# Four-layer sequence trunk: retention, convolution and stick-breaking attention with feed-forward blocks

A Trainium2 kernel in Tile, and a series of changes to it. Each change is traced through the code, then its result is given.

The kernel carries 256 tokens of width 1024 through four layers, whose mixer is chosen by `i % NM`, and keeps the residual in the tiles `x0` to `x3`. Weights arrive in chunks of two units; `unit` splits each into a high and a low F32R tile, and the matmuls add the partial products in PSUM tiles of one bank each, from the pools `acc` and `mis` with four slots each. In `stick`, each block of four heads gets three `mis` tiles: `logits` writes scores as keys by queries, `soft` forms a softplus on ScalarE and VectorE, `weights` adds suffix sums onto the same banks and takes `Exp`, and `mix` multiplies by the values. Inside `stick` the PE order is the order of the steps in `SB_ORDER`, while the other engines are scheduled from tile accesses. A tile takes its slot at its first write and frees it after its last access, and the waits between engines follow from those accesses.

## The inputs

The reference program's inputs, by name, type and shape:

~~~text
x: float32 [1, 256, 1024]
norm_mix: float32 [4, 1024]
norm_ffn: float32 [4, 1024]
ret_w_in: float32 [2, 1024, 6144]
ret_q_norm: float32 [2, 256]
ret_k_norm: float32 [2, 256]
ret_gn_w: float32 [2, 2048]
ret_gn_b: float32 [2, 2048]
ret_w_out: float32 [2, 2048, 1024]
conv_pw1_w: float32 [1, 1024, 2048]
conv_pw1_b: float32 [1, 2048]
conv_dw_w: float32 [1, 31, 1024]
conv_dw_b: float32 [1, 1024]
conv_ln_w: float32 [1, 1024]
conv_ln_b: float32 [1, 1024]
conv_pw2_w: float32 [1, 1024, 1024]
conv_pw2_b: float32 [1, 1024]
sb_w_in: float32 [1, 1024, 3072]
sb_q_norm: float32 [1, 64]
sb_k_norm: float32 [1, 64]
sb_w_out: float32 [1, 1024, 1024]
ffn_w1: float32 [4, 1024, 4096]
ffn_w2: float32 [4, 4096, 1024]
final_norm: float32 [1024]
~~~

## The kernel

This version passes the check below. Parts that the changes do not touch are left out, as marked.

~~~python
import numpy as np
from contextlib import ExitStack
import concourse.bass as bass
import concourse.tile as tile
from concourse import mybir
from concourse._compat import with_exitstack
F32 = mybir.dt.float32
F32R = mybir.dt.float32r
I32 = mybir.dt.int32
AF = mybir.ActivationFunctionType
ALU = mybir.AluOpType
AX = mybir.AxisListType
P = 128
D = 1024
S = 256
DFF = 4096
DEPTH = 4
NM = 3
RH = 4
DK = 256
DV = 512
CH = 64
CW = 31
SH = 16
DH = 64
EPS = 1e-6
DST = 6
SB_ORDER = (
    "p00 p01 r p02 p03 p10 n0 p11 p12 p13 t0 p20 n1 l0 s0 p21 w02 p22 p23 n2 w00 t1 p30 l1 p31 p32 s1"
    " w01 w12 p33 w10 t2 w11 v00 n3 l2 s2 v01 w22 v02 v03 t3 w20 v10 l3 v11 s3 w32 w21 v12 v13 w31 w30"
    " m0 m1",
    "m2 m3",
)
TP = dict(
    pe2=42, pe3=0.0, pe5=4.4, po1=5.8, po1s=0.5, dv0=15.2, dv0s=1.05, po4=40.0, dv6=52.4,
    po5=64.8, dv5=80.5, sum1=38.7, sha=43.5, shb=44.0, shc=52.5, st1=55.1, fi0=50.0, st0=56.4,
    fi2=64.2, st2=71, fi4=71.4, st4=75.6, fi6=77.81, fi3=80.43, st6=80.2, st3=86.12, fi5=84.2,
    st5=95.3,
)
PE5, DV5 = 6, 7
MANUAL = {mybir.EngineType.DVE, mybir.EngineType.PE, mybir.EngineType.Pool, mybir.EngineType.Activation}
NEG = -1e30
def _b_pair(name, l, c0, nkb):
    return [(name, l, "b", kb, c0) for kb in range(nkb)]
def _plan():
    u = []
    for i in range(DEPTH):
        kind, j = i % NM, i // NM
        if kind == 0:
            for h in range(RH):
                u += _b_pair("ret_w_in", j, h * DK, 2)
                u += _b_pair("ret_w_in", j, D + h * DK, 2)
            for h in range(RH):
                u += [("ret_w_in", j, "a", kb, 2 * D + h * DV) for kb in range(4)]
            for h in range(RH):
# ... lines 56 to 68 left out
        else:
            for b in range(4):
                u += [("sb_w_in", j, "qk", kb, b * 256) for kb in range(4)]
            for c in range(2):
                u += [("sb_w_in", j, "a", kb, 2 * D + c * 512) for kb in range(4)]
# ... lines 74 to 81 left out
PLAN = _plan()
NUNIT = len(PLAN)
UPC = 2
NCHUNK = NUNIT // UPC
def _pack_weights(inp):
    out = np.empty((NCHUNK, P, UPC * 1024), np.float32)
    for n, (name, l, kind, kb, c0) in enumerate(PLAN):
        w = inp[name][l]
        nk, nc_ = (4, 256) if kind == "b" else (2, 512)
        blk = w[kb * nk * P : (kb + 1) * nk * P]
        if kind == "qk":
            blk = np.concatenate([blk[:, c0 : c0 + 256], blk[:, D + c0 : D + c0 + 256]], axis=1)
        else:
            blk = blk[:, c0 : c0 + nc_]
        o = out[n // UPC, :, (n % UPC) * 1024 : (n % UPC + 1) * 1024]
        o.reshape(P, nk, nc_)[...] = blk.reshape(nk, P, nc_).transpose(1, 0, 2)
    return out
def _param_cols():
    off, cols = 0, {}
    def add(key, n):
        nonlocal off
        cols[key] = off
        off += n
    add("norm_mix", DEPTH * 8)
    add("norm_ffn", DEPTH * 8)
    add("final", 8)
    for j in range(2):
        add(("rq", j), 2)
        add(("rk", j), 2)
        add(("gw", j), 16)
        add(("gb", j), 16)
    add("pw1b", 16)
    add("dww", 8 * CW)
    add("dwb", 8)
    add("lnw", 8)
    add("lnb", 8)
    add("pw2b", 8)
    add("sqe", 1)
    add("sqo", 1)
    add("sk", 1)
    return cols, off
PCOL, NPCOL = _param_cols()
NP0 = 2 * DEPTH * 8
def _pack_params(inp):
    out = np.zeros((P, NPCOL), np.float32)
    def put(key, vec):
        v = vec.reshape(-1, P).T
        out[:, PCOL[key] : PCOL[key] + v.shape[1]] = v
    put("norm_mix", inp["norm_mix"])
    put("norm_ffn", inp["norm_ffn"])
    put("final", inp["final_norm"])
    for j in range(2):
        put(("rq", j), inp["ret_q_norm"][j])
        put(("rk", j), inp["ret_k_norm"][j])
        put(("gw", j), inp["ret_gn_w"][j])
        put(("gb", j), inp["ret_gn_b"][j])
    put("pw1b", inp["conv_pw1_b"][0])
    dw = inp["conv_dw_w"][0]
    for t in range(8):
        out[:, PCOL["dww"] + t * CW : PCOL["dww"] + (t + 1) * CW] = dw[:, t * P : (t + 1) * P].T
    put("dwb", inp["conv_dw_b"][0])
    put("lnw", inp["conv_ln_w"][0])
    put("lnb", inp["conv_ln_b"][0])
    put("pw2b", inp["conv_pw2_b"][0])
    out[:DH, PCOL["sqe"]] = inp["sb_q_norm"][0]
    out[DH:, PCOL["sqo"]] = inp["sb_q_norm"][0]
    out[:DH, PCOL["sk"]] = inp["sb_k_norm"][0]
    out[DH:, PCOL["sk"]] = inp["sb_k_norm"][0]
    return out
def _const_cols():
    off, cols = 0, {}
    for key, n in [
        ("id", P), ("neg", P), ("U", P), ("m1", P), ("sc", 4), ("o32", 32), ("sel", 4),
        ("cos", S), ("sin", S), ("D", RH * 384),
    ]:
        cols[key] = off
        off += n
    return cols, off
CCOL, NCCOL = _const_cols()
def _consts():
    out = np.zeros((P, NCCOL), np.float32)
    def put(key, a):
        out[:, CCOL[key] : CCOL[key] + a.shape[1]] = a
    r = np.arange(P)
    put("id", np.eye(P))
    put("neg", np.where(r[:, None] >= r[None, :], NEG, 0.0))
    put("U", np.where(r[:, None] >= r[None, :], -1.0, 0.0))
    put("m1", np.full((P, P), -1.0))
    put("o32", np.full((P, 32), 1 / DK))
    put("sel", (r[:, None] // 32 == np.arange(4)[None, :]) / 32)
    put("sc", np.tile(np.array([[1 / 1024, 1 / 512, 1 / 256, 1 / 128]]), (P, 1)))
# ... lines 173 to 177 left out
    t = np.arange(S)
    key, tok = t[:, None], t[None, :]
    same = key // CH == tok // CH
    for h in range(RH):
        lg = np.log(1.0 - 2.0 ** (-5.0 - h))
        m = np.where(same, np.exp(lg * np.abs(tok - key)), np.where(key < tok, np.exp(lg * (tok - key)), 0.0))
        out[:, CCOL["D"] + h * 384 : CCOL["D"] + h * 384 + 256] = m[:P]
        out[:, CCOL["D"] + h * 384 + 256 : CCOL["D"] + (h + 1) * 384] = m[P:, P:]
    return out
def v3(ap, a, b):
    return ap.rearrange("p (a b) -> p a b", a=a, b=b)
class Trunk:
    def __init__(self, ctx, tc, xT, w, prm, cst, out):
        self.tc, self.nc = tc, tc.nc
        self.w_d, self.out_d, self.x_d = w, out, xT
        pool = lambda name, bufs, **k: ctx.enter_context(tc.tile_pool(name=name, bufs=bufs, **k))
        self.cp = pool("cp", 1)
        self.raw = pool("raw", 3)
        self.wp = pool("wp", 5)
        self.zp = pool("zp", 1)
        self.big = pool("big", 36)
        self.t2 = pool("t2", 10)
        self.colp = pool("colp", 3)
        self.bc = pool("bc", 2)
        self.prp = pool("prp", 3)
        self.acc_p = pool("acc", 4, space=bass.MemoryType.PSUM)
        self.mis_p = pool("mis", 4, space=bass.MemoryType.PSUM)
        self.n = 0
        self.un = 0
        self.rawt = None
        nc = self.nc
        self.prm0 = self.cp.tile([P, NP0], F32, name="prm0", tag="prm0")
        self.prm = self.cp.tile([P, NPCOL - NP0], F32, name="prm", tag="prm")
        self.cst = self.cp.tile([P, NCCOL], F32, name="cst", tag="cst")
        self.rawt = self.raw.tile([P, UPC * 1024], F32, name="raw0", tag="raw")
        self.ones = self.cp.tile([P, 512], mybir.dt.bfloat16, name="ones", tag="ones")
# ... lines 214 to 216 left out
        for p in range(4):
            t = self.cp.tile([P, 512], F32, name=f"x{p}", tag=f"x{p}")
            nc.sync.dma_start(t, xT[:, p * 512 : (p + 1) * 512])
            self.x.append(t)
            if p == 0:
                nc.sync.dma_start(self.prm0, prm[:, :NP0])
            s = slice(p * 512, (p + 1) * 512)
            nc.sync.dma_start(self.rawt[:, s], w[0][:, s])
        self.raw1 = self.raw.tile([P, UPC * 1024], F32, name="raw1", tag="raw")
# ... lines 226 to 230 left out
        self.cst_d = cst
        self.id = self.c("id", P)
    def warm(self, n):
        ps = self.mis()
        for _ in range(n):
            self.tc.keep_in_program_order(
                self.nc.tensor.matmul(ps, self.ones[:, :P], self.ones, start=True, stop=True, skip_group_check=True)
            )
    def nm(self, s):
        self.n += 1
        return f"{s}_{self.n}"
    def c(self, key, n, o=0):
        return self.cst[:, CCOL[key] + o : CCOL[key] + o + n]
    def p(self, key, o=0, n=1):
        a = PCOL[key] + o
        return self.prm0[:, a : a + n] if a < NP0 else self.prm[:, a - NP0 : a - NP0 + n]
    def sc(self, k):
        return self.c("sc", 1, {1024: 0, 512: 1, 256: 2, 128: 3}[k])
    def acc(self):
        return self.acc_p.tile([P, 512], F32, name=self.nm("acc"), tag="acc")
    def mis(self):
        return self.mis_p.tile([P, 512], F32, name=self.nm("mis"), tag="mis")
    def bigt(self, dt=F32):
        return self.big.tile([P, 512], dt, name=self.nm("big"), tag="big")
    def tmp(self, n=512, dt=F32):
        return self.t2.tile([P, 512], dt, name=self.nm("t2"), tag="t2")[:, :n]
    def col(self, n, tag):
        return self.colp.tile([P, n], F32, name=self.nm(tag), tag=tag)
    def unit(self, key):
        nc = self.nc
        assert PLAN[self.un] == key, (PLAN[self.un], key)
        o = self.un % UPC
        if o == 0 and self.un:
            self.rawt = self.raw1
            if self.un > UPC:
                self.rawt = self.raw.tile([P, UPC * 1024], F32, name=self.nm("raw"), tag="raw")
# ... lines 267 to 275 left out
        hi = self.wp.tile([P, 1024], F32R, name=self.nm("wh"), tag="wh")
        lo = self.wp.tile([P, 1024], F32R, name=self.nm("wl"), tag="wl")
        n = 512 if self.un < UPC else 1024
        for i in range(0, 1024, n):
            s = slice(i, i + n)
            nc.scalar.copy(hi[:, s], src[:, s])
            nc.vector.tensor_sub(lo[:, s], src[:, s], hi[:, s])
        self.un += 1
        return hi, lo
    def table(self, name):
        self.tc.keep_in_program_order(self.nc.scalar.preload_act_table_set(name))
    def split(self, src, eng="act"):
        nc = self.nc
        o = self.bigt(F32R)
        (nc.scalar.copy if eng == "act" else nc.vector.tensor_copy)(o[:, :S], src)
        nc.vector.tensor_sub(o[:, S:], src, o[:, :S])
        return o
    def rsqrt(self, m, n, tag):
# ... lines 294 to 306 left out
        return y
    def colsum(self, dst, src, sc, start=True, stop=True):
        return self.nc.tensor.matmul(dst, src, sc, start=start, stop=stop, skip_group_check=True)
    def bcast(self, cols, tag, bufs=2):
        nc = self.nc
        ps = self.mis()
        for t in range(2):
            nc.tensor.matmul(
                ps[:, t * P : (t + 1) * P], cols[:, t : t + 1].to_broadcast([P, P]), self.id, start=True, stop=True
            )
        b = self.bc.tile([P, S], F32, name=self.nm(tag), tag=tag, bufs=bufs)
        nc.scalar.copy(b, ps[:, :S])
        return b
    def b2(self, b):
        return b.unsqueeze(1).to_broadcast([P, 2, S])
    def norm_begin(self):
        self.z = [None] * 8
        self.sq = None
    def norm_pair(self, p, wkey, wo, sq=True):
        nc = self.nc
        x = self.x[p]
        if wkey is not None:
            for j in range(2):
                s = slice(j * S, (j + 1) * S)
                wc = self.p(wkey, wo + 2 * p + j)
                z = self.zp.tile([P, 512], F32R, name=self.nm("z"), tag=f"z{2 * p + j}")
                nc.scalar.activation(out=z[:, :S], in_=x[:, s], func=AF.Copy, scale=wc)
                nc.vector.scalar_tensor_tensor(
                    out=z[:, S:], in0=x[:, s], scalar=wc, in1=z[:, :S], op0=ALU.mult, op1=ALU.subtract
                )
                self.z[2 * p + j] = z
        if sq:
            self.norm_sq(p)
    def norm_sq(self, p):
        nc = self.nc
        q = self.tmp()
        nc.scalar.activation(out=q, in_=self.x[p], func=AF.Square)
        if self.sq is None:
            self.sq = q
        else:
            a = self.tmp()
            (nc.vector if p == 3 and self.quick else nc.gpsimd).tensor_add(a, self.sq, q)
            self.sq = a
    def norm_r(self, halves=True):
        nc = self.nc
        sq, n = self.sq, 2
        if halves:
            sq, n = self.tmp(S), 1
            nc.gpsimd.tensor_add(sq, self.sq[:, :S], self.sq[:, S:])
        ps = self.mis()
        for t in range(2):
            for j in range(n):
                self.colsum(ps[:, t : t + 1], sq[:, j * S + t * P : j * S + (t + 1) * P], self.sc(1024), j == 0, j == n - 1)
        m = self.col(2, "rm")
        nc.vector.tensor_scalar(out=m, in0=ps[:, :2], scalar1=EPS, scalar2=None, op0=ALU.add)
# ... lines 362 to 364 left out
    def zs(self, k):
        return self.z[k]
    def mm_b(self, ps, w, acts, k0, first, last, before=None):
        nc = self.nc
        wh, wl = v3(w[0], 4, 256), v3(w[1], 4, 256)
        for kk in range(4):
            if before is not None:
# ... lines 372 to 374 left out
            for m in range(2):
                o = ps[:, m * S : (m + 1) * S]
                cs = slice(m * P, (m + 1) * P)
                st = first and kk == 0 and m == 0
                en = last and kk == 3
                kw = dict(skip_group_check=True)
                nc.tensor.matmul(o, wh[:, kk, cs], ah, start=st, stop=False, **kw)
                nc.tensor.matmul(o, wh[:, kk, cs], al, start=False, stop=False, **kw)
                nc.tensor.matmul(o, wl[:, kk, cs], ah, start=False, stop=en, **kw)
    def mm_n(self, ps, w, acts, k0, first, last, ms):
        nc = self.nc
        wh, wl = v3(w[0], 4, 256), v3(w[1], 4, 256)
        kw = dict(skip_group_check=True)
        for kk in range(4):
            a = acts(k0 + kk)
            for m in ms:
                o = ps[m][:, :S]
                cs = slice(m * P, (m + 1) * P)
                nc.tensor.matmul(o, wh[:, kk, cs], a[:, :S], start=first and kk == 0, stop=False, **kw)
                nc.tensor.matmul(o, wh[:, kk, cs], a[:, S:], start=False, stop=False, **kw)
                nc.tensor.matmul(o, wl[:, kk, cs], a[:, :S], start=False, stop=last and kk == 3, **kw)
    def mm_w(self, ps, w, acts, k0, first, last):
        nc = self.nc
        wh, wl = v3(w[0], 4, 256), v3(w[1], 4, 256)
        kw = dict(skip_group_check=True)
        for kk in range(4):
            a = acts(k0 + kk)
            for m in range(2):
                cs = slice(m * P, (m + 1) * P)
                nc.tensor.matmul(ps[m], wh[:, kk, cs], a, start=first and kk == 0, stop=False, **kw)
                nc.tensor.matmul(ps[m][:, :S], wl[:, kk, cs], a[:, :S], start=False, stop=last and kk == 3, **kw)
    def pair_b(self, name, l, c0, acts, nkb=2):
        ps = self.acc()
        for kb in range(nkb):
            w = self.unit((name, l, "b", kb, c0))
            self.mm_b(ps, w, acts, kb * 4, kb == 0, kb == nkb - 1)
        return ps
    def pair_w(self, name, l, c0, acts, nkb=2):
        nc = self.nc
        ps = [self.acc(), self.acc()]
        for kb in range(nkb):
            w = self.unit((name, l, "b", kb, c0))
            self.mm_w(ps, w, acts, kb * 4, kb == 0, kb == nkb - 1)
        o = self.tmp()
        for m in range(2):
            s = slice(m * S, (m + 1) * S)
            nc.scalar.copy(o[:, s], ps[m][:, S:])
            nc.vector.tensor_add(o[:, s], ps[m][:, :S], o[:, s])
        return o
    def res_pairs(self, name, l, acts, nkb, group, evac, before=None):
        for g in range(4 // group):
            ps = [self.acc() for _ in range(group)]
            for kb in range(nkb):
                if before is not None:
                    before(kb)
                for p in range(group):
                    w = self.unit((name, l, "b", kb, (g * group + p) * 256))
                    self.mm_b(ps[p], w, acts, kb * 4, kb == 0, kb == nkb - 1)
                    if kb == nkb - 1:
                        evac(g * group + p, ps[p])
# ... lines 435 to 495 left out
    def final_sum(self, q, m):
        for t in range(2):
            self.tc.keep_in_program_order(self.colsum(
                self.fst[:, t : t + 1], q[:, m * S + t * P : m * S + (t + 1) * P], self.sc(1024), False, m == 1
            ))
    def turn(self, p, xw, js=(0, 1), ts=(1, 0)):
        nc = self.nc
        for j in js:
            for t in ts:
                c = (p % 2) * S + j * P
                self.tc.keep_in_program_order(
                    nc.tensor.transpose(self.rows[t][:, c : c + P], xw[:, j * S + t * P : j * S + (t + 1) * P], self.id)
                )
# ... lines 509 to 556 left out
    def retention(self, j, nxt):
# ... lines 558 to 657 left out
        for h in range(RH):
# ... lines 659 to 685 left out
            G = self.col(2, "G")
# ... lines 687 to 697 left out
            for e in range(2):
# ... lines 699 to 701 left out
                for f in range(2):
                    cc = h * 4 + e * 2 + f
                    s = slice(f * S, (f + 1) * S)
                    nc.scalar.activation(
                        out=a[:, s], in_=u[:, s], func=AF.Identity,
                        scale=self.p(("gw", j), cc), bias=self.p(("gb", j), cc),
                    )
                pr = self.tmp()
                nc.vector.tensor_mul(pr, a, sg[e])
                y += [self.split(pr[:, :S], "dve"), self.split(pr[:, S:], "dve")]
        self.out_proj("ret_w_out", j, y, 4, 2, nxt)
    def out_proj(self, name, l, y, nkb, group, nxt, bias=None, before=None):
# ... lines 714 to 716 left out
        def evac(p, ps):
            x = self.x[p]
            if bias is None:
                nc.vector.tensor_add(x, ps, x)
            else:
                for f in range(2):
                    s = slice(f * S, (f + 1) * S)
                    nc.vector.scalar_tensor_tensor(
                        out=x[:, s], in0=ps[:, s], scalar=self.p(bias, 2 * p + f), in1=x[:, s],
                        op0=ALU.add, op1=ALU.add,
                    )
            self.norm_pair(p, *nxt)
        self.res_pairs(name, l, acts, nkb, group, evac, before)
    def mm_a(self, ps, w, kb):
        nc = self.nc
        wh, wl = v3(w[0], 2, 512), v3(w[1], 2, 512)
        for kk in range(2):
            k = kb * 2 + kk
            z = self.zs(k)
            zh, zl = z[:, :S], z[:, S:]
            for t in range(2):
                s = slice(t * P, (t + 1) * P)
                nc.tensor.matmul(ps[t], zh[:, s], wh[:, kk], start=k == 0, stop=False, skip_group_check=True)
                nc.tensor.matmul(ps[t], zh[:, s], wl[:, kk], start=False, stop=False, skip_group_check=True)
                nc.tensor.matmul(ps[t], zl[:, s], wh[:, kk], start=False, stop=k == 7, skip_group_check=True)
    def conv(self, j, nxt):
        nc = self.nc
# ... lines 744 to 748 left out
        for i in range(0, len(todo), 4):
            d = self.bigt()
            grp = todo[i : i + 4]
            while grp:
# ... lines 753 to 755 left out
                nc.gpsimd.tensor_mul(
                    v3(d[:, o : o + n * P], n, P), self.id.unsqueeze(1).to_broadcast([P, n, P]),
                    self.p("dww", t * CW + w, n).unsqueeze(2).to_broadcast([P, n, P]),
                )
                for e in range(n):
                    dgs[t, w + e] = d[:, o + e * P : o + (e + 1) * P]
                grp = grp[n:]
        def gate_in(p, pg):
            u, sg = self.tmp(), self.tmp()
            nc.vector.tensor_mul(v3(u, 2, S), v3(pg, 2, S), self.b2(rb))
            for f in range(2):
                s = slice(f * S, (f + 1) * S)
                nc.scalar.activation(out=sg[:, s], in_=u[:, s], func=AF.Sigmoid, bias=self.p("pw1b", 8 + 2 * p + f))
            return sg
        def glu(p, pa, sg):
            va = self.tmp()
            nc.vector.tensor_mul(v3(va, 2, S), v3(pa, 2, S), self.b2(rb))
            for f in range(2):
                s = slice(f * S, (f + 1) * S)
                o = self.bigt()
                nc.gpsimd.memset(o[:, : CW - 1], 0.0)
                nc.vector.scalar_tensor_tensor(
                    out=o[:, CW - 1 : CW - 1 + S], in0=va[:, s], scalar=self.p("pw1b", 2 * p + f), in1=sg[:, s],
                    op0=ALU.add, op1=ALU.mult,
                )
                hc.append(o)
        with self.tc.manual_schedule(engines={mybir.EngineType.PE, mybir.EngineType.DVE}):
            w = [self.unit(("conv_pw1_w", j, "b", kb, c)) for c in (D, 0) for kb in range(2)]
            pg, pa = self.acc(), self.acc()
            self.mm_b(pg, w[0], self.zs, 0, True, False)
            self.mm_b(pg, w[1], self.zs, 4, False, True, lambda kk: self.norm_r(False) if kk == 3 else None)
            self.mm_b(pa, w[2], self.zs, 0, True, False)
            rb = self.bcast(self.r, "rb")
            sg = gate_in(0, pg)
            self.mm_b(pa, w[3], self.zs, 4, False, True)
            glu(0, pa, sg)
        for p in range(1, 4):
# ... lines 793 to 798 left out
        db = lambda t: self.p("dwb", t)
        kw = dict(skip_group_check=True)
        cc = [self.bigt() for _ in range(8)]
        halves = lambda t: (t()[:, :S], t()[:, :S])
        r0, r1, r4, r5 = halves(self.mis), halves(self.bigt), halves(self.bigt), halves(self.bigt)
        r6, r7, pb2, pb3 = self.acc()[:, :S], self.acc()[:, :S], self.acc(), self.acc()
        pb2, pb3, pb5 = pb2[:, :S], pb3[:, :S], pb2[:, S:]
        def tap_dve(t, w, a, first=False, bias=False):
            if bias:
                nc.vector.tensor_scalar(
                    out=a, in0=tap(t, w), scalar1=wc(t, w), scalar2=db(t), op0=ALU.mult, op1=ALU.add
                )
            elif first:
                nc.vector.tensor_scalar(out=a, in0=tap(t, w), scalar1=wc(t, w), scalar2=None, op0=ALU.mult)
            else:
                nc.vector.scalar_tensor_tensor(out=a, in0=tap(t, w), scalar=wc(t, w), in1=a, op0=ALU.mult, op1=ALU.add)
        def tap_pool(t, w, a, first=False, bias=False):
            pr = a if first else self.prp.tile([P, S], F32, name=self.nm("pr"), tag="pr")
            if bias:
                nc.scalar.activation(out=pr, in_=tap(t, w), func=AF.Identity, scale=wc(t, w), bias=db(t))
            else:
                nc.scalar.activation(out=pr, in_=tap(t, w), func=AF.Copy, scale=wc(t, w))
            if not first:
                nc.gpsimd.tensor_add(a, a, pr)
        def tap_pe(t, w, o, first, last):
            nc.tensor.matmul(o, dgs[t, w], tap(t, w), start=first, stop=last, **kw)
        L = {"n": 0}
        def stats(d):
            nc.scalar.activation(out=cc[d][:, S:], in_=cc[d][:, :S], func=AF.Square)
            n = L["n"]
            L["n"] += 1
            for t in range(2):
                for e in range(2):
                    i = t * 2 + e
                    self.colsum(
                        L["st"][:, i : i + 1], cc[d][:, e * S + t * P : e * S + (t + 1) * P], self.sc(1024),
                        n == 0 and i == 0, n == 7,
                    )
        def sum_1():
            nc.gpsimd.tensor_add(cc[1][:, :S], r1[0], r1[1])
        def shift_a():
            L["ps"] = self.mis()
            for t in range(2):
                self.colsum(L["ps"][:, t : t + 1], cc[1][:, t * P : (t + 1) * P], self.sc(128))
        def shift_b():
            s0 = self.col(2, "lns")
            nc.vector.tensor_copy(s0, L["ps"][:, :2])
            L["s"] = self.bcast(s0, "Gb")
            L["st"] = self.mis()
        def shift_c():
            nc.gpsimd.tensor_sub(cc[1][:, :S], cc[1][:, :S], L["s"])
        def fin(d, a, b):
            c = cc[d][:, :S]
            if b is None:
                nc.vector.tensor_sub(c, a, L["s"])
            else:
                e = nc.gpsimd if d == 4 else nc.vector
                e.tensor_sub(c, a, L["s"])
                e.tensor_add(c, c, b)
        def fin_pe(d, o):
            nc.vector.scalar_tensor_tensor(
                out=cc[d][:, :S], in0=o, scalar=db(d), in1=L["s"], op0=ALU.add, op1=ALU.subtract
            )
        def fin_5():
            nc.gpsimd.tensor_sub(r5[0], r5[0], L["s"])
            nc.gpsimd.tensor_add(r5[0], r5[0], r5[1])
            c = cc[5][:, :S]
            nc.vector.tensor_add(c, pb5, c)
            nc.vector.tensor_add(c, c, r5[0])
# ... lines 868 to 870 left out
        NP = CW - PE5
        tpe = {}
        for n, (t, w) in enumerate(todo):
            tpe[t, w] = TP["pe2"] + 0.432 * n + (TP["pe3"] if n >= CW else 0) + (TP["pe5"] if n >= 2 * CW else 0)
        for w in range(CW):
# ... lines 876 to 907 left out
        with self.tc.manual_schedule(engines=MANUAL):
            for _, _, f, a in sorted(ev, key=lambda x: x[:2]):
                f(*a)
            st = L["st"]
        sv = self.col(4, "lnv")
        nc.vector.tensor_copy(sv, st[:, :4])
        mean, msq = v3(sv, 2, 2)[:, :, 0], v3(sv, 2, 2)[:, :, 1]
        mc, m2, m = self.col(2, "lnc"), self.col(2, "lnm2"), self.col(2, "lnm")
        nc.vector.tensor_copy(mc, mean)
        self.warm(2)
        mb = self.bcast(mc, "lnb", 1)
        self.warm(2)
        nc.vector.tensor_mul(m2, mean, mean)
        nc.vector.scalar_tensor_tensor(out=m, in0=msq, scalar=EPS, in1=m2, op0=ALU.add, op1=ALU.subtract)
        rs = self.rsqrt(m, 2, "v")
        for d in range(8):
            nc.gpsimd.tensor_sub(cc[d][:, :S], cc[d][:, :S], mb)
        rsb = self.bcast(rs, "lnr", 1)
        self.warm(9)
        y = []
        for p in range(4):
            for f in range(2):
                d = 2 * p + f
                u, yp = self.tmp(S), self.tmp(S)
                nc.vector.tensor_mul(u, cc[d][:, :S], rsb)
                nc.scalar.activation(out=yp, in_=u, func=AF.Silu, scale=self.p("lnw", d), bias=self.p("lnb", d))
                y.append(self.split(yp, "act" if d % 2 else "dve"))
        self.out_proj("conv_pw2_w", j, y, 2, 4, nxt, bias="pw2b")
    def stick(self, j, nxt):
        nc = self.nc
        self.table("natural_log_exp_and_others")
        kw = dict(skip_group_check=True)
        Ur, m1r, idr, negr = (self.cp.tile([P, P], F32R, name=f"{k}r", tag=f"{k}r") for k in ("U", "m1", "id", "neg"))
        for t, key in ((Ur, "U"), (m1r, "m1"), (idr, "id"), (negr, "neg")):
            nc.vector.tensor_copy(t, self.c(key, P))
        G = {}
        def proj(b, kb):
            if kb == 0:
                G["p", b] = self.acc(), self.acc()
            w = self.unit(("sb_w_in", j, "qk", kb, b * 256))
            self.mm_a(G["p", b], w, kb)
        def rnorm():
            self.norm_r(False)
            G["r64"], G["rr"] = self.col(2, "r64"), self.col(4, "rr")
            nc.vector.tensor_scalar(out=G["r64"], in0=self.r2, scalar1=1.0 / DH, scalar2=None, op0=ALU.mult)
            rr = v3(G["rr"], 2, 2)
            nc.vector.tensor_scalar(out=rr[:, :, 0], in0=self.r, scalar1=DH ** -0.5, scalar2=None, op0=ALU.mult)
            nc.vector.tensor_copy(rr[:, :, 1], self.r)
        def norm(b):
            pss = G["p", b]
            m = self.col(16, "qkm")
            for t in range(2):
                sq = self.tmp()
                nc.scalar.activation(out=sq, in_=pss[t], func=AF.Square)
                ss = self.col(8, f"sbs{t}")
                nc.vector.tensor_reduce(out=ss, in_=v3(sq, 8, DH), op=ALU.add, axis=AX.X)
                nc.vector.tensor_scalar(
                    out=m[:, t * 8 : t * 8 + 8], in0=ss, scalar1=G["r64"][:, t : t + 1], scalar2=EPS,
                    op0=ALU.mult, op1=ALU.add,
                )
            rs = self.rsqrt(m, 16, "qk")
            f = self.col(16, "sbf")
            nc.vector.tensor_mul(v3(f, 4, 4), v3(rs, 4, 4), G["rr"].unsqueeze(2).to_broadcast([P, 4, 4]))
            for t in range(2):
                sc = self.tmp()
                nc.vector.tensor_mul(
                    v3(sc, 8, DH), v3(pss[t], 8, DH), f[:, t * 8 : t * 8 + 8].unsqueeze(2).to_broadcast([P, 8, DH])
                )
                G["sc", b, t] = sc
        def trans(b):
            for isk in range(2):
                pt = self.mis()
                for pr in range(2):
                    for t in range(2):
                        nc.tensor.transpose(
                            pt[:, pr * S + t * P : pr * S + (t + 1) * P],
                            G["sc", b, t][:, isk * S + pr * P : isk * S + (pr + 1) * P], self.id,
                        )
                if isk:
                    G["k", b] = self.bigt()
                    nc.scalar.activation(out=G["k", b], in_=pt, func=AF.Copy, scale=self.p("sk"))
                else:
                    G["q", b] = self.bigt(), self.bigt()
                    for e, g in enumerate(("sqe", "sqo")):
                        nc.scalar.activation(out=G["q", b][e], in_=pt, func=AF.Copy, scale=self.p(g))
        def logits(b):
            z2, z0, z1 = self.mis(), self.mis(), self.mis()
            zb = G["z", b] = [z0, z1, z2]
            kT, qT = G["k", b], G["q", b]
            for h in range(4):
                pr, e = divmod(h, 2)
                nc.tensor.matmul(
                    zb[2][:, h * P : (h + 1) * P], kT[:, pr * S + P : (pr + 1) * S],
                    qT[e][:, pr * S + P : (pr + 1) * S], start=h == 0, stop=False, **kw,
                )
            nc.tensor.matmul(v3(zb[2], 4, P), idr, negr.unsqueeze(1).to_broadcast([P, 4, P]), start=False, stop=True, **kw)
            for pr in range(2):
                for e in range(2):
                    nc.tensor.matmul(
                        zb[pr][:, e * S : (e + 1) * S], kT[:, pr * S : pr * S + P],
                        qT[e][:, pr * S : (pr + 1) * S], start=e == 0, stop=False, **kw,
                    )
                nc.tensor.matmul(
                    v3(zb[pr], 2, S)[:, :, :P], idr, negr.unsqueeze(1).to_broadcast([P, 2, P]),
                    start=False, stop=True, **kw,
                )
        def soft(b):
            zb = G["z", b]
            for i in (2, 0, 1):
                ab, ex, ln, l = self.tmp(), self.tmp(), self.tmp(), self.tmp()
                nc.scalar.activation(out=ab, in_=zb[i], func=AF.Abs)
                nc.scalar.activation(out=ex, in_=ab, func=AF.Exp, scale=-1.0)
                nc.scalar.activation(out=ln, in_=ex, func=AF.Ln, bias=1.0)
                nc.vector.scalar_tensor_tensor(out=l, in0=zb[i], scalar=0.0, in1=ln, op0=ALU.max, op1=ALU.add)
                lh, ll = self.bigt(F32R), self.bigt(F32R)
                nc.vector.tensor_copy(lh, l)
                nc.vector.tensor_sub(ll, l, lh)
                G["l", b, i] = lh, ll
        def weights(b, i):
            zb = G["z", b]
            for x in G["l", b, i]:
                nc.tensor.matmul(zb[i], Ur, x, start=False, stop=True, **kw)
            if i < 2:
                o = v3(zb[i], 2, S)[:, :, P:]
                for x in G["l", b, 2]:
                    nc.tensor.matmul(o, m1r, v3(x[:, i * S : (i + 1) * S], 2, P), start=False, stop=True, **kw)
            G["A", b, i] = self.bigt()
            nc.scalar.activation(out=G["A", b, i], in_=zb[i], func=AF.Exp)
        def values(cb, kb):
            if kb == 0:
                G["pv", cb] = self.acc(), self.acc()
            pv = G["pv", cb]
            w = self.unit(("sb_w_in", j, "a", kb, 2 * D + cb * 512))
            self.mm_a(pv, w, kb)
            if kb == 3:
                for t in range(2):
                    G["v", cb, t] = self.bigt()
                    nc.scalar.activation(out=G["v", cb, t], in_=pv[t], func=AF.Copy, scale=self.r[:, t : t + 1])
        def mix(b):
            A = [G["A", b, i] for i in range(3)]
            yb = self.mis()
            for h in range(4):
                pr, e = divmod(h, 2)
                hd = b * 4 + h
                vs = slice((hd % 8) * DH, (hd % 8 + 1) * DH)
                o = yb[e * DH : (e + 1) * DH, pr * S : (pr + 1) * S]
                nc.tensor.matmul(
                    o, G["v", hd // 8, 0][:, vs], A[pr][:, e * S : (e + 1) * S], start=True, stop=False, **kw
                )
                nc.tensor.matmul(
                    o[:, P:], G["v", hd // 8, 1][:, vs], A[2][:, h * P : (h + 1) * P], start=False, stop=True, **kw
                )
            G["y"] += [self.split(yb[:, :S]), self.split(yb[:, S:])]
        G["y"] = []
        table = {
            "p": proj, "r": rnorm, "n": norm, "t": trans, "l": logits, "s": soft, "w": weights, "v": values, "m": mix
        }
        def go(steps):
            for step in steps.split():
                table[step[0]](*(int(c) for c in step[1:]))
        def between(kb):
            if kb == 1:
                go(SB_ORDER[1])
        with self.tc.manual_schedule(engines={mybir.EngineType.PE}):
            go(SB_ORDER[0])
            self.out_proj("sb_w_out", j, G["y"], 2, 4, nxt, before=between)
    def run(self):
        self.epsc = self.cp.tile([P, 1], F32, name="epsc", tag="epsc")
        self.table("silu_and_others")
        self.quick = False
        self.norm_begin()
        for p in range(4):
            self.norm_pair(p, "norm_mix", 0, False)
        for i in range(DEPTH):
            kind, j = i % NM, i // NM
# ... lines 1083 to 1087 left out
@with_exitstack
def trunk_kernel(ctx: ExitStack, tc: tile.TileContext, *args):
    Trunk(ctx, tc, *args).run()
def kernel(**inputs):
    import concourse.bacc as _bacc
    from concourse.bass_utils import run_bass_kernel_spmd as _run
    inp = {k: np.asarray(a) for k, a in inputs.items()}
    xT = np.ascontiguousarray(inp["x"][0].T.reshape(8, P, S).transpose(1, 0, 2).reshape(P, 8 * S))
    arrays = {
        "in_x": xT,
        "in_w": _pack_weights(inp),
        "in_prm": _pack_params(inp),
        "in_cst": _consts(),
    }
    nc = _bacc.Bacc("TRN2", target_bir_lowering=False, num_devices=1)
    args = [
        nc.dram_tensor(n, a.shape, mybir.dt.from_np(a.dtype), kind="ExternalInput").ap() for n, a in arrays.items()
    ]
    args.append(nc.dram_tensor("out_0", (S, D), F32, kind="ExternalOutput").ap())
    with tile.TileContext(nc, schedule_with_timeline_sim=True) as tc:
        trunk_kernel(tc, *args)
    r = _run(nc, [arrays], core_ids=[0])
# ... lines 1110 to 1112 left out
~~~

## The check

Each version is built for the chip and then run in the instruction-level simulator with its race detector on. The run must end, and the outputs must be finite and agree with the reference within bounds. A version can fail by a data race (a PSUM bank conflict among them), a semaphore race, a deadlock, NaN or inf, wrong values, a read of memory that it has not written, or a refusal by the build. The simulator fills memory that was never written with NaN and refuses most reads of bytes that still belong to an earlier tile. Tile gives a tile its slot at its first write; tiles of one tag take their slots in the order in which the code first writes them, while other ready work may be reordered; a deadlock over slots is found when the kernel is built.

## Change 1, to the kernel above

~~~diff
--- before.py
+++ after.py
@@ -1052,10 +1052,10 @@
                 vs = slice((hd % 8) * DH, (hd % 8 + 1) * DH)
                 o = yb[e * DH : (e + 1) * DH, pr * S : (pr + 1) * S]
                 nc.tensor.matmul(
-                    o, G["v", hd // 8, 0][:, vs], A[pr][:, e * S : (e + 1) * S], start=True, stop=False, **kw
+                    o, G["v", hd // 8, 0][:, vs], A[e][:, pr * S : (pr + 1) * S], start=True, stop=False, **kw
                 )
                 nc.tensor.matmul(
-                    o[:, P:], G["v", hd // 8, 1][:, vs], A[2][:, h * P : (h + 1) * P], start=False, stop=True, **kw
+                    o[:, P:], G["v", hd // 8, 1][:, vs], A[2][:, (2 * e + pr) * P : (2 * e + pr + 1) * P], start=False, stop=True, **kw
                 )
             G["y"] += [self.split(yb[:, :S]), self.split(yb[:, S:])]
         G["y"] = []
~~~

In `mix`, the change reads each head's weights from `A[e]` at column `pr * S`, and its second-key-block weights from `A[2]` at `(2 * e + pr) * P`; `logits` and `weights` stay as printed. Two things are to be checked: whether the `A[e]` block read for head `h` holds that head's weights, and whether the `A[2]` block read for head `h` is the one `logits` wrote for it.

`logits` stores the first key block of head `h`, with `pr, e = divmod(h, 2)`, at `zb[pr][:, e * S : (e + 1) * S]`. So `zb[0]` holds heads 0 and 1 and `zb[1]` holds heads 2 and 3. `weights` takes `Exp` of the whole of `zb[i]` into `G["A", b, i]`, so `A` keeps that layout. `mix` now reads `A[e][:, pr * S : (pr + 1) * S]`. Head 1 (`pr` 0, `e` 1) gets `A[1]` columns 0–255, which are head 2's. Head 2 (`pr` 1, `e` 0) gets `A[0]` columns 256–511, which are head 1's. Heads 0 and 3 read their own.

`zb[2]` is written at `h * P`, and the read is at `(2 * e + pr) * P`. Head 1 reads column 256, head 2's block; head 2 reads column 128, head 1's block.

The value slice `vs` still follows `hd`, so in each of the four blocks heads 1 and 2 multiply their own values by each other's weights: 8 of 16 heads. Every column read was written, so the numbers are finite, but the attention output entering `sb_w_out` is wrong.

Verdict: it gives wrong values.

Result: the version gave wrong values.

~~~text
output 0 (1, 256, 1024): relative error 1.849e-01 (under 2e-2 is asked for); farthest at (0, 144, 179): -1.7272893190383911 for 7.846146106719971
~~~

## Change 2, to the kernel above

~~~diff
--- before.py
+++ after.py
@@ -116,8 +116,7 @@
     add("lnw", 8)
     add("lnb", 8)
     add("pw2b", 8)
-    add("sqe", 1)
-    add("sqo", 1)
+    add("sq", 1)
     add("sk", 1)
     return cols, off
 PCOL, NPCOL = _param_cols()
@@ -143,8 +142,8 @@
     put("lnw", inp["conv_ln_w"][0])
     put("lnb", inp["conv_ln_b"][0])
     put("pw2b", inp["conv_pw2_b"][0])
-    out[:DH, PCOL["sqe"]] = inp["sb_q_norm"][0]
-    out[DH:, PCOL["sqo"]] = inp["sb_q_norm"][0]
+    out[:DH, PCOL["sq"]] = inp["sb_q_norm"][0]
+    out[DH:, PCOL["sq"]] = inp["sb_q_norm"][0]
     out[:DH, PCOL["sk"]] = inp["sb_k_norm"][0]
     out[DH:, PCOL["sk"]] = inp["sb_k_norm"][0]
     return out
@@ -937,8 +936,8 @@
         nc = self.nc
         self.table("natural_log_exp_and_others")
         kw = dict(skip_group_check=True)
-        Ur, m1r, idr, negr = (self.cp.tile([P, P], F32R, name=f"{k}r", tag=f"{k}r") for k in ("U", "m1", "id", "neg"))
-        for t, key in ((Ur, "U"), (m1r, "m1"), (idr, "id"), (negr, "neg")):
+        Ur, m1r = (self.cp.tile([P, P], F32R, name=f"{k}r", tag=f"{k}r") for k in ("U", "m1"))
+        for t, key in ((Ur, "U"), (m1r, "m1")):
             nc.vector.tensor_copy(t, self.c(key, P))
         G = {}
         def proj(b, kb):
@@ -983,37 +982,37 @@
                             pt[:, pr * S + t * P : pr * S + (t + 1) * P],
                             G["sc", b, t][:, isk * S + pr * P : isk * S + (pr + 1) * P], self.id,
                         )
-                if isk:
-                    G["k", b] = self.bigt()
-                    nc.scalar.activation(out=G["k", b], in_=pt, func=AF.Copy, scale=self.p("sk"))
-                else:
-                    G["q", b] = self.bigt(), self.bigt()
-                    for e, g in enumerate(("sqe", "sqo")):
-                        nc.scalar.activation(out=G["q", b][e], in_=pt, func=AF.Copy, scale=self.p(g))
+                G["qk"[isk], b] = self.bigt()
+                nc.scalar.activation(out=G["qk"[isk], b], in_=pt, func=AF.Copy, scale=self.p(("sq", "sk")[isk]))
         def logits(b):
-            z2, z0, z1 = self.mis(), self.mis(), self.mis()
-            zb = G["z", b] = [z0, z1, z2]
+            zb = G["z", b] = [self.mis(), self.mis(), self.mis()]
             kT, qT = G["k", b], G["q", b]
-            for h in range(4):
-                pr, e = divmod(h, 2)
+            def near(pr, e):
+                r = slice(e * DH, (e + 1) * DH)
                 nc.tensor.matmul(
-                    zb[2][:, h * P : (h + 1) * P], kT[:, pr * S + P : (pr + 1) * S],
-                    qT[e][:, pr * S + P : (pr + 1) * S], start=h == 0, stop=False, **kw,
-                )
-            nc.tensor.matmul(v3(zb[2], 4, P), idr, negr.unsqueeze(1).to_broadcast([P, 4, P]), start=False, stop=True, **kw)
-            for pr in range(2):
-                for e in range(2):
-                    nc.tensor.matmul(
-                        zb[pr][:, e * S : (e + 1) * S], kT[:, pr * S : pr * S + P],
-                        qT[e][:, pr * S : (pr + 1) * S], start=e == 0, stop=False, **kw,
-                    )
+                    zb[e][:, pr * S : (pr + 1) * S], kT[r, pr * S : pr * S + P], qT[r, pr * S : (pr + 1) * S],
+                    start=pr == 0, stop=False, **kw,
+                )
+            def far(pr, e):
+                r = slice(e * DH, (e + 1) * DH)
+                o = (2 * e + pr) * P
                 nc.tensor.matmul(
-                    v3(zb[pr], 2, S)[:, :, :P], idr, negr.unsqueeze(1).to_broadcast([P, 2, P]),
-                    start=False, stop=True, **kw,
-                )
+                    zb[2][:, o : o + P], kT[r, pr * S + P : (pr + 1) * S], qT[r, pr * S + P : (pr + 1) * S],
+                    start=pr == 0 and e == 0, stop=False, **kw,
+                )
+            def mask(z):
+                n = z.shape[1]
+                nc.vector.tensor_add(z, z, self.c("neg", P).unsqueeze(1).to_broadcast([P, n, P]))
+            far(0, 0), near(0, 1), far(1, 0)
+            mask(v3(zb[2][:, :S], 2, P))
+            near(0, 0), near(1, 1)
+            mask(v3(zb[1], 2, S)[:, :, :P])
+            near(1, 0), far(0, 1), far(1, 1)
+            mask(v3(zb[0], 2, S)[:, :, :P])
+            mask(v3(zb[2][:, S:], 2, P))
         def soft(b):
             zb = G["z", b]
-            for i in (2, 0, 1):
+            for i in (1, 2, 0):
                 ab, ex, ln, l = self.tmp(), self.tmp(), self.tmp(), self.tmp()
                 nc.scalar.activation(out=ab, in_=zb[i], func=AF.Abs)
                 nc.scalar.activation(out=ex, in_=ab, func=AF.Exp, scale=-1.0)
@@ -1052,10 +1051,10 @@
                 vs = slice((hd % 8) * DH, (hd % 8 + 1) * DH)
                 o = yb[e * DH : (e + 1) * DH, pr * S : (pr + 1) * S]
                 nc.tensor.matmul(
-                    o, G["v", hd // 8, 0][:, vs], A[pr][:, e * S : (e + 1) * S], start=True, stop=False, **kw
+                    o, G["v", hd // 8, 0][:, vs], A[e][:, pr * S : (pr + 1) * S], start=True, stop=False, **kw
                 )
                 nc.tensor.matmul(
-                    o[:, P:], G["v", hd // 8, 1][:, vs], A[2][:, h * P : (h + 1) * P], start=False, stop=True, **kw
+                    o[:, P:], G["v", hd // 8, 1][:, vs], A[2][:, (2 * e + pr) * P : (2 * e + pr + 1) * P], start=False, stop=True, **kw
                 )
             G["y"] += [self.split(yb[:, :S]), self.split(yb[:, S:])]
         G["y"] = []
~~~

The change replaces the two zero-padded query copies by 64-partition matmuls, regroups `zb` by `e`, and adds the mask with VectorE instead of an identity matmul. Two things are to be checked: whether matmuls from different partition halves never write one `zb` bank at the same time, and whether the `start=False` matmuls in `weights` accumulate onto the masked values that `mask` leaves in `zb`.

`far(0, 0)` and `far(1, 0)` write columns 0–255 of `zb[2]` from operand partitions 0–63; `far(0, 1)` and `far(1, 1)` write columns 256–511 from partitions 64–127. `near(pr, e)` writes `zb[e]`, so in `logits` `zb[0]` sees only the lower half and `zb[1]` only the upper. A `mis` tile is one 2,048-byte bank, so only `zb[2]` takes both halves. Between its pairs stands `mask(v3(zb[2][:, :S], 2, P))`. VectorE waits there for `far(1, 0)`, and `far(0, 1)` waits for that access to the same bank. The two row tiles never overlap.

Of the eight matmuls, `far(0, 0)`, `near(0, 1)` and `near(0, 0)` open their banks with `start=True`; the other five find clear bits and overwrite. All columns then have their bits set. The Trainium skill's page "PSUM — Partial Sum Buffer" says VectorE writes leave those bits alone, so the `start=False` products in `weights` add onto masked scores.

The grouping by `e` agrees throughout: `m1r` takes blocks `2 * e + pr` for `zb[e]`, and `mix` reads `A[e]` at `pr * S` and `A[2]` at `(2 * e + pr) * P`.

Verdict: it passes the check.

Result: the version passed the check.

## Change 3, on top of change 2

~~~diff
--- before.py
+++ after.py
@@ -26,9 +26,8 @@
 EPS = 1e-6
 DST = 6
 SB_ORDER = (
-    "p00 p01 r p02 p03 p10 n0 p11 p12 p13 t0 p20 n1 l0 s0 p21 w02 p22 p23 n2 w00 t1 p30 l1 p31 p32 s1"
-    " w01 w12 p33 w10 t2 w11 v00 n3 l2 s2 v01 w22 v02 v03 t3 w20 v10 l3 v11 s3 w32 w21 v12 v13 w31 w30"
-    " m0 m1",
+    "p00 p01 r p02 p03 p10 n0 p11 p12 p13 t0 p20 n1 l0 s0 p21 p22 p23 w02 w01 n2 t1 p30 l1 s1 p31 w00 p32 p33"
+    " w12 w11 t2 v00 n3 l2 s2 v01 w10 v02 v03 w22 w21 t3 v10 l3 s3 v11 w20 v12 v13 w32 w31 m0 w30 m1",
     "m2 m3",
 )
 TP = dict(
~~~

The change rewrites the first string of `SB_ORDER`, moving the `weights` steps so that each block's `w` steps run in the order 2, 1, 0 at new places. Two things are to be checked: whether every `logits`, `trans` and `mix` step finds its `mis` slots released by steps earlier in PE order, and whether the `p` and `v` steps still call `unit` in the order of `PLAN`.

`mis` has four slots. A `zb` tile is freed by the `Exp` of its `w` step, a `trans` tile by its ScalarE copy, which `logits` itself reads. After `l0` three are held, and `w02 w01` leave one. `t1` makes three; once copied, its two are free and `l1` makes four. `w00` and `w12 w11` leave one, `t2` makes three, `l2` four. `w10` and `w22 w21` leave one, `t3` three, `l3` four. `w20` and `w32 w31` leave one, so `m0` makes two; `w30` frees the last `zb` before `m1`. Every `w` step follows its block's `s` step. No step asks for a slot that a step to its right must free.

`PLAN` lists sixteen `qk` units, `b` by `kb`, then eight `a` units, `c` by `kb`. The string reads `p00` to `p33` in that order, with `p33` before `v00`, then `v00` to `v13`, so the `assert` in `unit` holds 24 times.

The four `acc` slots also suffice: `n0` precedes `p20`, `n1` precedes `p30`, `n2` precedes `v00` and `n3` precedes `v10`.

Verdict: it passes the check.

Result: the version passed the check.

## Change 4, on top of change 2

~~~diff
--- before.py
+++ after.py
@@ -1012,7 +1012,7 @@
             mask(v3(zb[2][:, S:], 2, P))
         def soft(b):
             zb = G["z", b]
-            for i in (1, 2, 0):
+            for i in (2, 0, 1):
                 ab, ex, ln, l = self.tmp(), self.tmp(), self.tmp(), self.tmp()
                 nc.scalar.activation(out=ab, in_=zb[i], func=AF.Abs)
                 nc.scalar.activation(out=ex, in_=ab, func=AF.Exp, scale=-1.0)
~~~

The change makes `soft` process the three logit tiles in the order 2, 0, 1 instead of 1, 2, 0. Two things are to be checked: whether each `Abs` and `max` read of `zb[i]` comes after every `mask` of that tile, and whether the new first-write order of the `t2` and `big` tiles lets each `G["l", b, i]` be written without waiting on a later PE step.

All four `mask` calls stand in `logits`, and in `SB_ORDER` each `l` step precedes the `s` step of its block. `Abs` reads all 512 columns of `zb[i]`. For tile 2 that covers `mask(v3(zb[2][:, :S], 2, P))` and `mask(v3(zb[2][:, S:], 2, P))`, so the first pass waits for both; tiles 0 and 1 have one mask each. The `ALU.max` operation also needs `ln`, which descends from that `Abs`. Every read therefore sees masked scores in any order of `i`.

A pass takes four of the ten `t2` slots. At `s0`, `s1` and `s2` the next block's two `sc` tiles are held for a later `t` step, which leaves eight: two passes. The third pass reuses slots whose last readers are `Exp`, `Ln`, the `max` operation and the two writes of `lh` and `ll`, all on ScalarE or VectorE.

`big` has 36 slots. At `s3`, the fullest, stand at most eight `A`, two `v`, four `l` tiles of block 2, `q` and `k`, and six new ones: 22. No `lh` or `ll` waits on a later PE step.

Verdict: it passes the check.

Result: the version passed the check.
